# A change to a kernel

A Trainium2 kernel in raw Bass for eight cores. Each change is traced through the code before it is run; then its result is given, and at the end why.

## The inputs

From the reference program:

~~~python
D_MODEL = 1024
BATCH = 8
SEQ = 4096
DEPTH = 2
N_EVEN = (DEPTH + 1) // 2
N_ODD = DEPTH // 2
RMS_EPS = 1e-5
LN_EPS = 1e-5
D_FF = 4 * D_MODEL
GM_WIDTH = D_MODEL
GM_GROUPS = 8
GM_CH = GM_WIDTH // GM_GROUPS
GM_CHUNK = 128
SSM_D_INNER = D_MODEL
SSM_HEADDIM = 64
SSM_HEADS = SSM_D_INNER // SSM_HEADDIM
SSM_GROUPS = 4
SSM_STATE = 128
SSM_CONV = 4
SSD_CHUNK = 128
SSM_CONV_DIM = SSM_D_INNER + 2 * SSM_GROUPS * SSM_STATE
IN_EVEN = 2 * GM_WIDTH + SSM_D_INNER + SSM_CONV_DIM + SSM_HEADS
MIX_EVEN = GM_WIDTH + SSM_D_INNER
ATTN_HEADS = 16
ATTN_KV_HEADS = 2
ATTN_HEAD_DIM = 64
ATTN_WINDOW = 128
ATTN_BLOCK = ATTN_WINDOW
QKV_DIM = (ATTN_HEADS + 2 * ATTN_KV_HEADS) * ATTN_HEAD_DIM
kernel_name = "hybrid_gmlp_ssd_swa_sinks"
def setup_inputs(seed: int = 0) -> dict:
    key = jax.random.key(seed)
    ks = jax.random.split(key, 24)
    nrm = jax.random.normal
    f32 = jnp.float32
    dt0 = jnp.exp(jax.random.uniform(ks[10], (N_EVEN, SSM_HEADS), f32, np.log(1e-3), np.log(1e-1)))
    return {
        "x": nrm(ks[0], (BATCH, SEQ, D_MODEL), f32),
        "norm_mix_g": 1.0 + 0.02 * nrm(ks[1], (DEPTH, D_MODEL), f32),
        "norm_mlp_g": 1.0 + 0.02 * nrm(ks[2], (DEPTH, D_MODEL), f32),
        "final_norm_g": 1.0 + 0.02 * nrm(ks[3], (D_MODEL,), f32),
        "w_in_even": nrm(ks[4], (N_EVEN, D_MODEL, IN_EVEN), f32) * D_MODEL ** -0.5,
        "w_out_even": nrm(ks[5], (N_EVEN, MIX_EVEN, D_MODEL), f32) * MIX_EVEN ** -0.5,
        "gm_ln_g": 1.0 + 0.02 * nrm(ks[6], (N_EVEN, GM_WIDTH), f32),
        "gm_ln_b": 0.02 * nrm(ks[7], (N_EVEN, GM_WIDTH), f32),
        "gm_w_s": nrm(ks[8], (N_EVEN, GM_GROUPS, GM_CHUNK, GM_CHUNK), f32) * 0.5 * GM_CHUNK ** -0.5,
        "gm_b_s": 1.0 + 0.02 * nrm(ks[9], (N_EVEN, GM_GROUPS, GM_CHUNK), f32),
        "ssm_conv_w": nrm(ks[11], (N_EVEN, SSM_CONV, SSM_CONV_DIM), f32) * SSM_CONV ** -0.5,
        "ssm_conv_b": 0.02 * nrm(ks[12], (N_EVEN, SSM_CONV_DIM), f32),
        "ssm_dt_bias": dt0 + jnp.log(-jnp.expm1(-dt0)),
        "ssm_a_log": jnp.log(jax.random.uniform(ks[13], (N_EVEN, SSM_HEADS), f32, 1.0, 16.0)),
        "ssm_d": 1.0 + 0.1 * nrm(ks[14], (N_EVEN, SSM_HEADS), f32),
        "ssm_norm_g": 1.0 + 0.02 * nrm(ks[15], (N_EVEN, SSM_D_INNER), f32),
        "w_qkv": nrm(ks[16], (N_ODD, D_MODEL, QKV_DIM), f32) * D_MODEL ** -0.5,
        "b_qkv": 0.02 * nrm(ks[17], (N_ODD, QKV_DIM), f32),
        "w_o": nrm(ks[18], (N_ODD, ATTN_HEADS * ATTN_HEAD_DIM, D_MODEL), f32) * (ATTN_HEADS * ATTN_HEAD_DIM) ** -0.5,
        "b_o": 0.02 * nrm(ks[19], (N_ODD, D_MODEL), f32),
        "attn_sinks": 0.5 * nrm(ks[20], (N_ODD, ATTN_HEADS), f32),
        "w_up": nrm(ks[21], (DEPTH, D_MODEL, D_FF), f32) * D_MODEL ** -0.5,
        "w_down": nrm(ks[22], (DEPTH, D_FF, D_MODEL), f32) * D_FF ** -0.5,
    }
~~~

## The kernel

This version passes the check below. Parts that the changes do not touch are left out, as marked.

~~~python
import numpy as np
from contextlib import ExitStack
import concourse.bass as bass
import concourse.mybir as mybir
from concourse.bass_utils import run_bass_kernel_spmd
F32 = mybir.dt.float32
BF16 = mybir.dt.bfloat16
AF = mybir.ActivationFunctionType
ALU = mybir.AluOpType
AX = mybir.AxisListType
PP_GMIX0, PP_GMLP0, PP_GMIX1, PP_GMLP1 = 0, 8, 16, 24
PP_CONVW, PP_CONVB, PP_BQ, PP_BK, PP_NG, PP_LNG, PP_LNB = 32, 96, 112, 120, 121, 129, 137
NPP = 145
BC_GF, BC_BO, BC_BV, BC_DTB, BC_ALOG, BC_DSK, BC_SINK = 0, 1024, 2048, 2176, 2192, 2208, 2224
# ... lines 15 to 21 stand in the diff
    def __init__(self, nc, st, name, per, unit=1):
        self.sem = st.enter_context(nc.semaphore(name))
        self.per, self.unit, self.given = per, unit, 0
    def at(self, t, k=0):
        return self.sem, (t * self.per + k + 1) * self.unit
    def inc(self, t, k=0):
        assert self.given == t * self.per + k, (self.given, t, k)
        self.given += 1
        return self.sem, self.unit
# ... lines 31 to 41 left out
def plan():
    pts = []
    def add(name, side=0, first=(), last=()):
        pts.append([name, list(first), list(last), side])
    for oc in range(16):
        add("cv%d" % oc, 1 if oc >= 4 and oc not in (5, 8) else 0, [oc // 4] if oc % 4 == 0 else [], [oc // 4] if oc % 4 == 3 else [])
    for i in range(8):
        add("z%d" % i, 0, [M_Z + i // 4] if i % 4 == 0 else [], [M_Z + i // 4] if i % 4 == 3 else [])
    for i in range(8):
        add("u%d" % i, 0, [M_U + i // 4] if i % 4 == 0 else [], [M_U + i // 4] if i % 4 == 3 else [])
    for i in range(8):
        add("v%d" % i, 2 if i == 7 else 0, [M_V + i] if i < 2 else [], [M_V + i - 6] if i >= 6 else [])
    for g in range(8):
        add("gm%d" % g, 1 if g in (2, 5) else 0)
    for s in range(1, 5):
        for g in range(4):
            add("s%d%d" % (s, g), 0 if (s, g) in ((1, 0), (4, 3)) else 1)
    for tc in range(4):
        add("wo%d" % tc, 0, range(M_WOUT, M_WOUT + 4) if tc == 0 else [], range(M_WOUT, M_WOUT + 4) if tc == 3 else [])
    add("ab", 4)
    for u in range(64):
        b = mlp_unit(u)[1]
# ... lines 64 to 76 stand in the diff
        u += len(p[3])
    assert u == 64, u
    return pts
# ... lines 80 to 85 stand in the diff
SCALE_D = [4 * q + i for q in range(4) for i in range(2)]
SCALE_AT = {}
for b_ in SCALE_M:
    i_ = [i for i, p in enumerate(PTS) if b_ in p[1]][0] - 2
    SCALE_AT.setdefault(NAMES[i_] if i_ >= 0 else "start", []).append(b_)
TWICE_M = [M_WOUT, M_WOUT + 2] + [M_MLP + 4 * q + 2 + n for q in range(4) for n in range(2)] + [M_WO, M_WO + 1]
TWICE_D = [4 * q + 2 + n for q in range(4) for n in range(2)]
class Slots:
    def __init__(self, NT, nb, nw, twice):
        self.NT, self.nb, self.nw, self.twice = NT, nb, nw, twice
        self.casts, self.fills, self.keeps = [[] for _ in range(nw)], [[] for _ in range(nw)], [[] for _ in range(nw)]
        for i in range(NT * nb):
# ... lines 98 to 103 left out
    def is_kept(self, t, b):
        return t == (1 if b in self.twice else 0) and t + 1 < self.NT
    def slot(self, t, b):
        return (t * self.nb + b) % self.nw
    def cast(self, t, b):
        return self.casts[self.slot(t, b)].index((t, b))
    def fill(self, t, b):
        return self.fills[self.slot(t, b)].index((t, b))
    def keep(self, t, b):
        return self.keeps[self.slot(t, b)].index((t, b))
    def after(self, t, b):
        i = t * self.nb + b + self.nw
        return divmod(i, self.nb) if i < self.NT * self.nb else None
def norm_order(NT):
    seq = [("a", 0, c) for c in range(4)]
    for t in range(NT):
        seq += [("b", t, c) for c in range(4)] + [("c", t, c) for c in range(4)]
        if t + 1 < NT:
# ... lines 122 to 124 left out
def build(NT=8):
    nc = bass.Bass("TRN2", target_bir_lowering=False)
    st = ExitStack()
    nidx = norm_order(NT)
    slots_m = Slots(NT, NBM, NWM, TWICE_M)
    slots_d = Slots(NT, NBD, NWD, TWICE_D)
# ... lines 131 to 140 left out
    w_qkv_d = dram("w_qkv", [1024, 1280], F32, "ExternalInput")
# ... lines 142 to 148 left out
    wscr_m = dram("wscr_m", [NBM, 128, 4096], BF16, "Internal")
    wscr_d = dram("wscr_d", [NBD, 128, 4096], BF16, "Internal")
    def cut(ap2d):
        return ap2d.rearrange("(kc p) c -> p kc c", p=128)
    def mlp_blocks(l):
        out = []
        for q in range(4):
            for i in range(2):
                c = 1024 * q + 512 * i
                out.append(cut(w_up_d[l, :, c:c + 512]))
            for n in range(2):
                out.append(cut(w_down_d[l, 1024 * q:1024 * (q + 1), 512 * n:512 * (n + 1)]))
        return out
# ... lines 162 to 171 stand in the diff
    gain_m.update({b: 16 for b in (30, 31, 32)})
    h = [sb("h%d" % i, [128, 4, 1024], F32) for i in range(2)]
    yTm = sb("yTm", [128, 8, 512], BF16)
# ... lines 175 to 202 left out
    kT = sb("kT", [128, 640], BF16)
# ... lines 204 to 212 left out
    K = 1024
    SCR_BYTES = 60 * K
    scr = sb("scr", [128, SCR_BYTES // 2], BF16)
    def sview(off, shape, dt):
# ... lines 217 to 220 left out
        assert off % 4 == 0 and off + nb <= SCR_BYTES, (off, nb)
# ... lines 222 to 239 left out
    Eb = [yTm[:, 4 + 2 * i:6 + 2 * i, :].rearrange("p a b -> p (a b)").bitcast(F32) for i in range(2)]
# ... lines 241 to 243 left out
    qT = sview(0, [8, 512], BF16)
    aoT = sview(8 * K, [4, 8, 128], BF16)
# ... lines 246 to 256 left out
    def bank(b):
        return pairs[b // 2][:, (b % 2) * 512:(b % 2 + 1) * 512]
    def bank16(b):
        return pairs[b // 2][:].bitcast(BF16)[:, (b % 2) * 1024:(b % 2 + 1) * 1024]
    def ppc(c):
        return pp[:, c:c + 1]
# ... lines 263 to 285 left out
    gm_r = sig("gm_r", 1)
# ... lines 287 to 293 left out
    v_nyt = sig("v_nyt", 1)
    p_mu = [sig("p_mu%d" % i, 64) for i in range(2)]
    v_mu = [sig("v_mu0", 64), sig("v_mu1", 32)]
# ... lines 297 to 311 left out
    p_q = sig("p_q", 10)
# ... lines 313 to 316 left out
    p_wp = sig("p_wp", 8)
# ... lines 318 to 328 left out
    a_q = sig("a_q", 9)
    a_p = sig("a_p", 64)
    a_es = sig("a_es", 4)
    a_ao = sig("a_ao", 4)
# ... lines 333 to 350 left out
    v_v = sig("v_v", 1)
    v_mx = sig("v_mx", 32)
    v_nm = sig("v_nm", 32)
    v_pt = sig("v_pt", 32)
# ... lines 355 to 357 left out
    v_at = sig("v_at", 4)
    v_wp = sig("v_wp", 8)
# ... lines 360 to 366 left out
    g_bo = sig("g_bo", 4)
    def view_m(t, b):
        return ring_m[(t * NBM + b) % NWM][:, 0:8 * cols_m[b]].rearrange("p (k c) -> p k c", c=cols_m[b])
    def view_d(t, b):
        return ring_d[(t * NBD + b) % NWD][:].rearrange("p (k c) -> p k c", c=512)
    def ready_m(t, b):
        if t == 0 and b in SCALE_M:
            return m_scaled.at(SCALE_M.index(b))
        k = slots_m.slot(t, b)
        return m_cast[k].at(slots_m.cast(t, b)) if slots_m.is_cast(t, b) else m_fill[k].at(slots_m.fill(t, b))
    def ready_d(t, b):
        if t == 0 and b in SCALE_D:
            return d_scaled.at(SCALE_D.index(b))
# ... lines 380 to 385 left out
    def used_m(t, b):
        if b < M_V:
            return p_in.at(t, 4 * b + 3)
        if b < M_WOUT:
# ... lines 390 to 401 stand in the diff
    def heads(n):
        j, e = divmod(n % 8, 2)
        return n // 8, 8 * e + 2 * j, e
    def added(t, u, L):
        return v_mu[1].at(t, 8 * (u // 16) + u % 16 - 8) if L else v_mu[0].at(t, u)
    def hidden_free(t, u, L):
        q, r = divmod(u, 16)
        return a_hid[L].at(t, 8 * q + r) if r < 8 else added(t, u, L)
    def sync_program(sp):
# ... lines 411 to 418 left out
        def load_x(t, c):
            if c >= 2:
                sp.wait_ge(*v_ny.at(nidx["a", t, c - 2]))
# ... lines 422 to 431 left out
        def keep_m(t, b):
            if slots_m.is_kept(t, b):
                sp.wait_ge(*ready_m(t, b))
                k, n = slots_m.slot(t, b), 8 * cols_m[b]
# ... lines 436 to 441 left out
        def refill_m(t, b):
            nxt = slots_m.after(t, b)
            if nxt and not slots_m.is_cast(*nxt):
# ... lines 445 to 449 left out
                k, n = slots_m.slot(*nxt), 8 * cols_m[b2]
# ... lines 451 to 467 left out
        for t in range(NT):
# ... lines 469 to 490 left out
        for c in range(4):
            sp.wait_ge(*o_out[c].at(NT - 1))
    def pool_program(pool):
        pool.dma_start(out=view_m(0, 0), in_=blk_m[0]).then_inc(*m_cast[0].inc(0))
# ... lines 495 to 509 left out
        for b in range(1, NWM):
            pool.dma_start(out=view_m(0, b), in_=blk_m[b]).then_inc(*m_cast[b].inc(0))
# ... lines 512 to 521 left out
        def cast_m(t, b):
            nxt = slots_m.after(t, b)
            if nxt and slots_m.is_cast(*nxt):
# ... lines 525 to 527 left out
                pool.dma_start(out=view_m(*nxt), in_=blk_m[nxt[1]]).then_inc(*m_cast[slots_m.slot(*nxt)].inc(slots_m.cast(*nxt)))
# ... lines 529 to 535 left out
        def pt(t, name):
            for b in LAST[name]:
                cast_m(t, b)
            if t == 0 and name == "tl0":
                for b in range(NWD):
                    pool.dma_start(out=view_d(0, b), in_=blk_d[b]).then_inc(*d_cast[b].inc(0))
            if t:
                for u in SIDE[name]:
                    side(t - 1, u)
                if name == "tl4":
                    final(t - 1, 3)
# ... lines 547 to 552 left out
        def rsqrt(out, in_, n, eps):
            pool.tensor_scalar(out=in_, in0=in_, scalar1=eps, scalar2=None, op0=ALU.add).then_inc(*g_eps.inc(g_eps.given))
            pool.wait_ge(*g_eps.at(g_eps.given - 1))
            return pool.tensor_tensor(out=out, in0=in_, in1=mhalf[:, 0:n], op=ALU.pow)
        def norm_r(q, t, c):
            i = nidx[q, t, c]
            pool.wait_ge(*a_nsq.at(i))
            rsqrt(nrs[:, i % 4:i % 4 + 1], nss[:, i % 4:i % 4 + 1], 1, 1024.0 * EPS).then_inc(*g_nrs.inc(i))
# ... lines 561 to 566 left out
        for c in range(4):
            norm_r("a", 0, c)
        for t in range(NT):
            for name in NAMES:
# ... lines 571 to 574 left out
                elif name in ("wo1", "wo2", "wo3", "ab"):
                    norm_r("b", t, 3 if name == "ab" else int(name[2]) - 1)
                elif name in ("b60", "b62", "b63"):
                    norm_r("c", t, int(name[1:]) // 2 - 30 if name != "b63" else 2)
                elif name[0] == "g":
# ... lines 580 to 583 left out
                elif name[0] == "s":
# ... lines 585 to 604 left out
                elif name == "wo0":
                    groups_r(t, 3)
                elif name == "bd":
                    norm_r("c", t, 3)
                    if t == 0:
                        pool.wait_ge(*c_in[5].at(0))
                    for c in range(4):
                        pool.wait_ge(*v_ny.at(nidx["c", t, c]))
                        pool.tensor_tensor(out=h[t % 2][:, c, :], in0=h[t % 2][:, c, :], in1=bcv(BC_BO, 1024), op=ALU.add).then_inc(*g_bo.inc(t, c))
# ... lines 614 to 621 stand in the diff
                    pool.tensor_copy(out=vtok[:, 0, :], in_=vtok[:, 4, :]).then_inc(*g_kv.inc(t, 1))
                pt(t, name)
        for u in range(64):
            side(NT - 1, u)
        final(NT - 1, 3)
    def tensor_program(pe):
        pe.wait_ge(*set_pool.at(2))
        def norm_t(q, t, c, free=None):
            i = nidx[q, t, c]
            pe.wait_ge(*v_ny.at(i))
            if free:
                pe.wait_ge(*free)
            if i >= 2:
                pe.wait_ge(*v_nyt.at(i - 2))
            for j in range(8):
                m = pe.transpose(out=bank16(3 if q == "a" else 4 + i % 2)[:, j * 128:(j + 1) * 128], in_=ys[i % 2][:, j * 128:(j + 1) * 128], identity=ident_bf[:])
            m.then_inc(*p_nt.inc(i))
        def unit(t, u, L):
            q, blk, what = mlp_unit(u)
# ... lines 641 to 652 stand in the diff
            if u == mlp_first_unit(blk):
                pe.wait_ge(*ready)
            yT = yTd if L else yTm
            if u == 0:
                pe.wait_ge(*v_nyt.at(nidx["d" if L else "b", t, 3]))
# ... lines 658 to 664 left out
            m.then_inc(*p_mu[L].inc(t, u))
        def pt(t, name):
            if t:
                for u in SIDE[name]:
                    unit(t - 1, u, 1)
        for c in range(4):
            norm_t("a", 0, c, free=v_nyt.at(c - 1) if c else None)
        for t in range(NT):
            for oc in range(16):
                w = view_m(t, M_XBC + oc // 4)
                if oc % 4 == 0:
                    pe.wait_ge(*ready_m(t, M_XBC + oc // 4))
                if oc == 0:
                    pe.wait_ge(*v_nyt.at(nidx["a", t, 3]))
                if oc >= 4:
# ... lines 680 to 686 stand in the diff
                if oc == 10:
                    if t:
                        pe.wait_ge(*v_nyt.at(nidx["d", t - 1, 3]))
                    else:
                        pe.wait_ge(*set_dve.at(1))
                        pe.wait_ge(*v_nyt.at(nidx["a", 0, 3]))
                    for tc in range(4):
# ... lines 694 to 700 stand in the diff
                n, tc = divmod(i, 4)
                w = view_m(t, M_Z + n)
                if tc == 0:
                    pe.wait_ge(*ready_m(t, M_Z + n))
# ... lines 705 to 709 left out
                for k in range(8):
                    m = pe.matmul(bank(i % 4), lhsT=yTm[:, k, tc * 128:(tc + 1) * 128], rhs=w[:, k, :], start=k == 0, stop=k == 7)
# ... lines 712 to 722 left out
                elif i < 6:
# ... lines 724 to 740 left out
            for i in range(8):
                w = view_m(t, M_U + i // 4)
                if i % 4 == 0:
                    pe.wait_ge(*ready_m(t, M_U + i // 4))
                pe.wait_ge(*(a_z.at(t, 4 + i) if i < 4 else a_u.at(t, i - 4)))
                for k in range(8):
                    m = pe.matmul(bank(i % 4), lhsT=w[:, k, (i % 4) * 128:(i % 4 + 1) * 128], rhs=yTm[:, k, :], start=k == 0, stop=k == 7)
# ... lines 748 to 760 left out
            for i in range(8):
                tc, n = divmod(i, 2)
                w = view_m(t, M_V + n)
                if tc == 0:
                    pe.wait_ge(*ready_m(t, M_V + n))
                pe.wait_ge(*(a_u.at(t, 4 + i) if i < 4 else a_v.at(t, i - 4)))
                for k in range(8):
                    m = pe.matmul(bank(i % 4), lhsT=yTm[:, k, tc * 128:(tc + 1) * 128], rhs=w[:, k, :], start=k == 0, stop=k == 7)
# ... lines 769 to 845 left out
            for tc in range(4):
                for n in range(2):
                    if tc == 0:
                        for k in range(2):
                            pe.wait_ge(*ready_m(t, M_WOUT + 2 * n + k))
# ... lines 851 to 854 left out
                    elif i == 2:
                        pe.wait_ge(*v_t.at(t, 10))
                    elif i >= 3:
                        pe.wait_ge(*v_wo.at(t, i - 3))
                    pe.wait_ge(*v_mb.at(t, tc))
                    for k in range(16):
                        w = view_m(t, M_WOUT + 2 * n + k // 8)
# ... lines 862 to 866 left out
                if tc:
                    norm_t("b", t, tc - 1, free=v_pa.at(t, 3))
                pt(t, "wo%d" % tc)
            pt(t, "ab")
            norm_t("b", t, 3)
            for u in range(64):
                unit(t, u, 0)
                if u in (61, 63):
                    norm_t("c", t, (u - 61) // 2)
                pt(t, "b%d" % u)
            pt(t, "bc")
# ... lines 878 to 914 stand in the diff
                    cs = slice(tc * 128, (tc + 1) * 128)
# ... lines 916 to 923 stand in the diff
                if n >= 2:
                    i = n - 2
                    tc, hd, e = heads(i)
                    pe.wait_ge(*v_pt.at(t, i))
                    if i % 8 == 0:
                        pe.wait_ge(*(v_at.at(t, tc - 1) if tc else v_nyt.at(nidx["c", t, 3])))
                    for x in range(2):
                        for hf in range(2):
                            m = pe.matmul(pairs[2][:, (hd + x) * 64:(hd + x + 1) * 64], lhsT=PT[i % 2][:, 2 * x + hf, :], rhs=vtok[:, tc + hf, e * 64:(e + 1) * 64], start=hf == 0, stop=hf == 1)
                    m.then_inc(*p_pv.inc(t, i))
# ... lines 934 to 943 stand in the diff
                        pe.wait_ge(*v_nyt.at(nidx["a", t + 1, i // 8]))
                    for e in range(2):
                        for hf in range(2):
                            m = pe.transpose(out=bank16(2 + i % 2)[:, (2 * e + hf) * 128:(2 * e + hf + 1) * 128], in_=Pb[i % 2][:, e, hf * 128:(hf + 1) * 128], identity=ident_bf[:])
# ... lines 948 to 977 stand in the diff
            unit(NT - 1, u, 1)
    def scalar_program(act):
        act.wait_ge(*c_in[1].at(0))
        act.activation(out=aneg[:], in_=bcv(BC_ALOG, 16), func=AF.Exp).then_inc(*set_act.inc(0))
        def norm_sq(q, t, c):
            i = nidx[q, t, c]
            if q == "a":
                act.wait_ge(*(x_in[c % 2].at(t - 1, c // 2) if t else x0_in[c].at(0)))
                src = xs[c % 2] if t else h[0][:, c, :]
            else:
                act.wait_ge(*(v_wo.at(t, 2 * c + 1) if q == "b" else v_mu[0].at(t, 57 + 2 * c) if q == "c" else v_wp.at(t, 2 * c + 1)))
                src = h[t % 2][:, c, :]
            if i >= 2:
                act.wait_ge(*p_nt.at(i - 2))
            act.activation(out=ys[i % 2][:], in_=src, func=AF.Square, accum_out=nss[:, i % 4:i % 4 + 1]).then_inc(*a_nsq.inc(i))
        def unit(t, u, L):
            q, blk, what = mlp_unit(u)
            if what[0] == "up":
                bk = bank(6 + u % 2 if L else u % 4)
                if L:
                    act.wait_ge(*p_mu[1].at(t, u))
                    act.activation(out=bk, in_=bk, func=AF.Relu).then_inc(*a_rl.inc(t, 8 * q + what[1]))
                    act.wait_ge(*a_rl.at(t, 8 * q + what[1]))
                else:
                    act.wait_ge(*v_mu[0].at(t, u))
                act.activation(out=hid[:, what[1], :], in_=bk, func=AF.Square).then_inc(*a_hid[L].inc(t, 8 * q + what[1]))
            elif L and q == 3 and what[2] == 1:
                tc = what[1]
                act.wait_ge(*added(t, u, 1))
# ... lines 1007 to 1010 left out
        def pt(t, name):
            if t:
                for u in late + SIDE[name][:-1]:
                    unit(t - 1, u, 1)
                late[:] = SIDE[name][-1:]
        for c in range(4):
            norm_sq("a", 0, c)
        act.wait_ge(*set_dve.at(0))
        for t in range(NT):
            def conv_in(oc):
# ... lines 1021 to 1023 left out
                act.activation(out=acc[oc % 4], in_=bank(oc % 4), func=AF.Identity, bias=ppc(PP_CONVB + oc), scale=ppc(PP_CONVW + 48 + oc)).then_inc(*a_cv.inc(t, oc))
# ... lines 1025 to 1036 left out
            for i in range(8):
# ... lines 1038 to 1043 left out
                elif i < 6:
# ... lines 1045 to 1047 left out
            for i in range(8):
                if i == 0:
                    if t == 0:
                        act.wait_ge(*gm_r.at(7))
# ... lines 1052 to 1054 left out
                    act.activation(out=dts[:, 3, :], in_=dts[:, 2, :], func=AF.Ln, bias=1.0).then_inc(*a_dt.inc(t, 1))
# ... lines 1056 to 1069 left out
            def exps(tc, g):
# ... lines 1071 to 1076 left out
                for hh in range(4):
                    c = tc * 16 + 4 * g + hh
                    a = act.activation(out=Eb[g % 2][:, hh * 128:(hh + 1) * 128], in_=bank(1)[:, hh * 128:(hh + 1) * 128], func=AF.Exp, bias=dts[:, 10, c:c + 1])
# ... lines 1080 to 1109 left out
            for tc in range(4):
                if tc == 1:
                    normed(3)
                if tc:
                    norm_sq("b", t, tc - 1)
                pt(t, "wo%d" % tc)
            norm_sq("b", t, 3)
            pt(t, "ab")
            for u in range(64):
                unit(t, u, 0)
                if u in (59, 61, 63):
                    norm_sq("c", t, (u - 59) // 2)
                pt(t, "b%d" % u)
# ... lines 1123 to 1137 stand in the diff
                    sl = ast[:, tc % 2]
                    act.wait_ge(*v_nm.at(t, n))
                    if n >= 2:
                        act.wait_ge(*p_pt.at(t, n - 2))
                    for i in range(2):
                        act.activation(out=Pb[n % 2][:, i, :], in_=bank(n % 2)[:, i * 256:(i + 1) * 256], func=AF.Exp, bias=sl[:, 1, hd + i:hd + i + 1], scale=0.125, accum_out=sl[:, 2, hd + i:hd + i + 1]).then_inc(*a_p.inc(t, 2 * n + i))
# ... lines 1144 to 1147 left out
                if n >= 11 and n % 8 == 3:
                    tc = n // 8 - 1
                    act.wait_ge(*p_ao.at(t, tc))
# ... lines 1151 to 1163 stand in the diff
    def vector_program(dve):
        dve.wait_ge(*c_in[0].at(0))
        dve.wait_ge(*c_in[1].at(0))
# ... lines 1167 to 1175 left out
        for hd in range(16):
            dve.tensor_scalar(out=identD[:, hd, :], in0=ident_f, scalar1=bcv(BC_DSK + hd, 1), scalar2=None, op0=ALU.mult)
        def norm_y(q, t, c):
            i = nidx[q, t, c]
            src = xs[c % 2] if q == "a" and t else h[t % 2][:, c, :]
            dve.wait_ge(*g_nrs.at(i))
            dve.tensor_scalar(out=ys[i % 2][:], in0=src, scalar1=nrs[:, i % 4:i % 4 + 1], scalar2=None, op0=ALU.mult).then_inc(*v_ny.inc(i))
        def norm_e(q, t, c):
            i = nidx[q, t, c]
            dve.wait_ge(*p_nt.at(i))
            yT = yTd if q == "d" else yTm
            dve.tensor_copy(out=yT[:, :, c * 128:(c + 1) * 128], in_=bank16(3 if q == "a" else 4 + i % 2).rearrange("p (j t) -> p j t", t=128)).then_inc(*v_nyt.inc(i))
# ... lines 1188 to 1191 left out
        def scale_m(b):
            dve.wait_ge(*m_cast[b % NWM].at(b // NWM))
            scale(view_m(0, b), gain_m[b], m_scaled.inc(SCALE_M.index(b)))
        def scale_d(b):
            dve.wait_ge(*d_cast[b % NWD].at(b // NWD))
            scale(view_d(0, b), 24, d_scaled.inc(SCALE_D.index(b)))
# ... lines 1198 to 1200 left out
        def unit(t, u, L):
# ... lines 1202 to 1210 left out
            dve.wait_ge(*p_mu[L].at(t, u))
            if what[0] == "up":
                dve.tensor_scalar(out=bk, in0=bk, scalar1=0.0, scalar2=None, op0=ALU.max).then_inc(*v_mu[L].inc(t, u))
            else:
                if r == 8:
                    dve.wait_ge(*(added(t, 16 * q - 1, L) if q else v_wp.at(t, 7) if L else v_wo.at(t, 7)))
                hv = h[t % 2][:, what[1], what[2] * 512:(what[2] + 1) * 512]
                dve.tensor_tensor(out=hv, in0=bk, in1=hv, op=ALU.add).then_inc(*v_mu[L].inc(t, 8 * q + r - 8 if L else u))
# ... lines 1219 to 1221 left out
        def pt(t, name):
            if t == 0:
                for b in SCALE_AT.get(name, ()):
                    scale_m(b)
            if t == 1 and name == "cv0":
                scale_d(0)
            if t:
                for u in late + SIDE[name][:-1]:
                    unit(t - 1, u, 1)
                late[:] = SIDE[name][-1:]
                if name == "tl4":
                    final(t - 1, 3)
        for c in range(4):
            norm_y("a", 0, c)
            if c:
                norm_e("a", 0, c - 1)
        norm_e("a", 0, 3)
        pt(0, "start")
        for t in range(NT):
            for oc in range(16):
# ... lines 1242 to 1245 left out
                dve.tensor_tensor(out=a_[:, 0:3], in0=a_[:, 0:3], in1=corr[:, oc, :], op=ALU.add).then_inc(*v_cv.inc(t, 4 * oc))
                dve.tensor_copy(out=tails[:, oc, :], in_=bk[:, 509:512]).then_inc(*v_tl.inc(t, oc))
                for i in range(1, 4):
                    dve.wait_ge(*v_cv.at(t, 4 * oc + i - 1))
                    dve.scalar_tensor_tensor(out=a_[:, i:512], in0=bk[:, 0:512 - i], scalar=ppc(PP_CONVW + (3 - i) * 16 + oc), in1=a_[:, i:512], op0=ALU.mult, op1=ALU.add).then_inc(*v_cv.inc(t, 4 * oc + i))
# ... lines 1251 to 1255 left out
                if oc == 12:
                    dve.wait_ge(*p_dt.at(t))
                    dve.tensor_tensor(out=dts[:, 0, :].rearrange("p (c h) -> p c h", h=16), in0=bank(5)[:, 0:64].rearrange("p (c h) -> p c h", h=16), in1=bcv(BC_DTB, 16).unsqueeze(1).to_broadcast([128, 4, 16]), op=ALU.add).then_inc(*v_dt.inc(t, 0))
                if oc == 13:
# ... lines 1260 to 1265 stand in the diff
                def tap(k, n):
                    return pp[:, PP_CONVW + 16 * k:PP_CONVW + 16 * (k + 1)].unsqueeze(2).to_broadcast([128, 16, n])
                if i == 0:
# ... lines 1269 to 1272 left out
                if i == 1:
                    dve.wait_ge(*v_co.at(t, 1))
                    dve.tensor_tensor(out=corr[:, :, 0:2], in0=corr[:, :, 0:2], in1=corr1[:, :, 0:2], op=ALU.add).then_inc(*v_co.inc(t, 2))
                    dve.tensor_tensor(out=corr1[:, :, 2:3], in0=tails[:, :, 2:3], in1=tap(2, 1), op=ALU.mult).then_inc(*v_co.inc(t, 3))
                if i == 2:
                    dve.wait_ge(*v_co.at(t, 3))
                    dve.tensor_tensor(out=corr[:, :, 0:1], in0=corr[:, :, 0:1], in1=corr1[:, :, 2:3], op=ALU.add).then_inc(*v_co.inc(t, 4))
# ... lines 1280 to 1283 left out
                if t == 0 and i == 6:
                    dve.wait_ge(*c_in[3].at(0))
                    for g in range(8):
                        dve.wait_ge(*gm_rs.at(g | 3))
                        dve.scalar_tensor_tensor(out=gmR[:, g, :], in0=bank(6 + g // 4)[:, (g % 4) * 128:(g % 4 + 1) * 128], scalar=ppc(PP_LNB + g), in1=bs_f[:, g * 128:(g + 1) * 128], op0=ALU.mult, op1=ALU.add).then_inc(*gm_r.inc(g))
# ... lines 1289 to 1291 left out
            for i in range(8):
                if i == 0:
                    dve.wait_ge(*a_dt.at(t, 1))
                    dve.scalar_tensor_tensor(out=dts[:, 4, :], in0=dts[:, 0, :], scalar=0.0, in1=dts[:, 3, :], op0=ALU.max, op1=ALU.add).then_inc(*v_dt.inc(t, 2))
# ... lines 1296 to 1321 left out
            for i in range(8):
# ... lines 1323 to 1329 left out
                elif tc:
# ... lines 1331 to 1342 left out
            for g in range(8):
# ... lines 1344 to 1346 left out
                dve.scalar_tensor_tensor(out=acc[g % 2].rearrange("p (c t) -> p c t", t=128), in0=bank(4 + g % 2).rearrange("p (c t) -> p c t", t=128), scalar=ppc(PP_LNG + g), in1=gmR[:, g, :].unsqueeze(1).to_broadcast([128, 4, 128]), op0=ALU.mult, op1=ALU.add).then_inc(*v_gm.inc(t, g))
# ... lines 1348 to 1353 left out
            for s in range(1, 5):
                tc = s - 1
                y_ = t1[tc % 2]
                for g in range(4):
# ... lines 1358 to 1365 left out
                    if g == 2:
                        dve.wait_ge(*v_t.at(t, 3 * tc))
                        dve.wait_ge(*p_y.at(t, tc))
                        dve.tensor_tensor(out=y_, in0=pairs[1][:], in1=y_, op=ALU.add).then_inc(*v_t.inc(t, 3 * tc + 1))
                        dve.wait_ge(*v_t.at(t, 3 * tc + 1))
                        dve.tensor_tensor(out=y_, in0=y_, in1=sz[:, tc, :], op=ALU.mult).then_inc(*v_t.inc(t, 3 * tc + 2))
                    if g == 3:
                        dve.wait_ge(*p_s.at(t, tc))
                        dve.wait_ge(*g_pm.at(t, tc))
                        dve.tensor_tensor(out=prevT[:], in0=pairs[2][:], in1=prevT[:], op=ALU.add).then_inc(*v_pa.inc(t, tc))
# ... lines 1376 to 1380 left out
            for tc in range(4):
                if tc:
                    norm_y("b", t, tc - 1)
                for n in range(2):
                    dve.wait_ge(*p_wo.at(t, 2 * tc + n))
                    hv = h[t % 2][:, tc, n * 512:(n + 1) * 512]
                    dve.tensor_tensor(out=hv, in0=bank((0, 1, 3)[(2 * tc + n) % 3]), in1=hv, op=ALU.add).then_inc(*v_wo.inc(t, 2 * tc + n))
                    if tc == 1 and n == 1:
                        mixed(3)
                if tc:
                    norm_e("b", t, tc - 1)
                pt(t, "wo%d" % tc)
            norm_y("b", t, 3)
            pt(t, "ab")
            norm_e("b", t, 3)
            for u in range(64):
                unit(t, u, 0)
                if u in (60, 62):
                    norm_y("c", t, u // 2 - 30)
                if u == 62:
                    norm_e("c", t, 0)
                pt(t, "b%d" % u)
            norm_y("c", t, 2)
            norm_e("c", t, 1)
            pt(t, "bc")
            norm_y("c", t, 3)
# ... lines 1407 to 1419 stand in the diff
                    sl = ast[:, tc % 2]
                    dve.wait_ge(*p_sc.at(t, n))
                    dve.tensor_reduce(out=sl[:, 0, hd:hd + 2], in_=bank(n % 2).rearrange("p (e s) -> p e s", s=256), axis=AX.X, op=ALU.max).then_inc(*v_mx.inc(t, n))
                    dve.wait_ge(*v_mx.at(t, n))
                    dve.scalar_tensor_tensor(out=sl[:, 1, hd:hd + 2], in0=sl[:, 0, hd:hd + 2], scalar=-0.125, in1=negsink[:, hd:hd + 2], op0=ALU.mult, op1=ALU.min).then_inc(*v_nm.inc(t, n))
                if n >= 8 and n % 8 == 0:
                    tc = n // 8 - 1
                    dve.wait_ge(*v_nm.at(t, n - 1))
                    dve.tensor_tensor(out=ast[:, tc % 2, 3, :], in0=bcv(BC_SINK, 16), in1=ast[:, tc % 2, 1, :], op=ALU.add).then_inc(*v_sk.inc(t, tc))
                if 0 <= n - 1 < 32:
# ... lines 1430 to 1433 left out
                    dve.tensor_copy(out=PT[i % 2], in_=bank16(2 + i % 2)[:, 0:512].rearrange("p (a b) -> p a b", b=128)).then_inc(*v_pt.inc(t, i))
                if n >= 9 and n % 8 == 1:
# ... lines 1436 to 1438 left out
                    dve.wait_ge(*a_p.at(t, 16 * tc + 15))
                    dve.tensor_tensor(out=sl[:, 5, :], in0=sl[:, 4, :], in1=sl[:, 2, :], op=ALU.add).then_inc(*v_sm.inc(t, tc))
                    dve.wait_ge(*v_sm.at(t, tc))
                    dve.reciprocal(out=sl[:, 5, :], in_=sl[:, 5, :]).then_inc(*v_rc.inc(t, tc))
                    dve.wait_ge(*v_rc.at(t, tc))
                    dve.wait_ge(*p_pv.at(t, 8 * tc + 7))
# ... lines 1445 to 1468 stand in the diff
        for u in range(64):
            unit(NT - 1, u, 1)
        final(NT - 1, 3)
# ... lines 1472 to 1479 left out
def _host_inputs(inp):
    f = lambda k: np.ascontiguousarray(np.asarray(inp[k], dtype=np.float32))
    col = lambda v: np.ascontiguousarray(v.reshape(-1, 128).T)
    pairs = np.concatenate([np.arange(64) + 64 * hd for j in range(8) for hd in (j, j + 8)])
# ... lines 1484 to 1492 left out
    assert pp.shape == (128, NPP), pp.shape
# ... lines 1494 to 1497 left out
    assert bc.shape == (1, NBC), bc.shape
# ... lines 1499 to 1505 left out
def kernel(**inputs):
    x = np.asarray(inputs["x"], dtype=np.float32)
    shared = _host_inputs(inputs)
    nc = build(NT=8)
# ... lines 1510 to 1516 left out
~~~

## The check

Each version is built for the chip and then run in the instruction-level simulator with its race detector on. The run must end, and the outputs must be finite and agree with the reference within bounds. A version can fail by a data race, a semaphore race, a deadlock, NaN or inf, wrong values, a read of memory that it has not written, or a refusal by the build. The simulator fills memory that was never written with NaN and refuses most reads of bytes that still belong to an earlier tile.

## Change 1, to the kernel above

~~~diff
--- before.py
+++ after.py
@@ -15,7 +15,7 @@
 NBC = 2240
 EPS = 1e-5
 NEG = -1e30
-M_XBC, M_Z, M_U, M_V, M_WOUT, M_MLP, M_QKV, M_WO, NBM = 0, 4, 6, 8, 10, 14, 30, 33, 35
+M_XBC, M_Z, M_U, M_V, M_WOUT, M_MLP, M_KV, M_Q, M_WO, NBM = 0, 4, 6, 8, 10, 14, 30, 31, 33, 35
 NBD = 16
 NWM, NWD = 4, 2
 class Sig:
@@ -64,13 +64,18 @@
         add("b%d" % u, 0, [M_MLP + b] if u == mlp_first_unit(b) else [], [M_MLP + b] if u == mlp_last_unit(b) else [])
     add("bc", 2)
     add("bd", 2)
-    for i in range(8):
-        add("q%d" % i, 0, [M_QKV + i // 4] if i % 4 == 0 else [], [M_QKV + i // 4] if i % 4 == 3 else [])
-    add("kv", 0, [M_QKV + 2], [M_QKV + 2])
+    def q(i):
+        add("q%d" % i, 0, [M_Q + i // 4] if i % 4 == 0 else [], [M_Q + i // 4] if i % 4 == 3 else [])
+    add("kv", 0, [M_KV], [M_KV])
+    q(0)
+    q(1)
     for n in range(34):
-        add("at%d" % n, 1 if n < 32 and n % 4 else 0)
+        tl = n >= 13 and n % 8 in (5, 6)
+        add("at%d" % n, 0 if n < 7 or tl else 2 if n == 32 else 1, [M_WO, M_WO + 1] if n == 13 else [])
+        if n < 6:
+            q(n + 2)
     for i in range(5):
-        add("tl%d" % i, 1 if i < 4 else 0, [M_WO, M_WO + 1] if i == 0 else [], [M_WO, M_WO + 1] if i == 3 else [])
+        add("tl%d" % i, (2, 2, 0, 2, 0)[i], [], [M_WO, M_WO + 1] if i == 2 else [])
     u = 0
     for p in pts:
         p[3] = list(range(u, u + p[3]))
@@ -80,6 +85,9 @@
 PTS = plan()
 NAMES = [p[0] for p in PTS]
 SIDE = {p[0]: p[3] for p in PTS}
+NEXT_Q = SIDE["at7"][0]
+NEXT_WO = [SIDE[n][0] for n in ("at15", "at23", "at31", "tl3")]
+assert all(u % 2 == 0 for u in NEXT_WO + [NEXT_Q])
 FIRST = {p[0]: p[1] for p in PTS}
 LAST = {p[0]: p[2] for p in PTS}
 SCALE_M = sorted(list(range(0, 10)) + [11, 13] + [M_MLP + 4 * q + i for q in range(4) for i in range(2)] + [30, 31, 32])
@@ -162,10 +170,10 @@
     blk_m = [cut(w_in_d[:, c:c + 512]) for c in (3072, 3584, 4096, 4608, 2048, 2560, 0, 512, 1024, 1536)]
     blk_m += [cut(w_out_d[1024 * k:1024 * (k + 1), 512 * n:512 * (n + 1)]) for n in range(2) for k in range(2)]
     blk_m += mlp_blocks(0)
-    blk_m += [cut(w_qkv_d[:, 0:512]), cut(w_qkv_d[:, 512:1024]), cut(w_qkv_d[:, 1024:1280])]
+    blk_m += [cut(w_qkv_d[:, 1024:1280]), cut(w_qkv_d[:, 0:512]), cut(w_qkv_d[:, 512:1024])]
     blk_m += [cut(w_o_d[:, 512 * n:512 * (n + 1)]) for n in range(2)]
     blk_d = mlp_blocks(1)
-    cols_m = [512] * 32 + [256, 512, 512]
+    cols_m = [512] * 30 + [256] + [512] * 4
     gain_m = {b: 0 for b in range(10)}
     gain_m.update({11: 32, 13: 32})
     gain_m.update({M_MLP + b: 8 for b in SCALE_D})
@@ -390,12 +398,12 @@
             return p_in.at(t, 38 + b - M_V)
         if b < M_MLP:
             return p_wo.at(t, 6 + (b - M_WOUT) // 2)
-        if b < M_QKV:
+        if b < M_KV:
             return p_mu[0].at(t, mlp_last_unit(b - M_MLP))
-        if b < M_QKV + 2:
-            return p_q.at(t, 4 * (b - M_QKV) + 3)
-        if b == M_QKV + 2:
-            return p_q.at(t, 9)
+        if b == M_KV:
+            return p_q.at(t, 1)
+        if b < M_WO:
+            return p_q.at(t, 2 + 4 * (b - M_Q) + 3)
         return p_wp.at(t, 6 + b - M_WO)
     def used_d(t, b):
         return p_mu[1].at(t, mlp_last_unit(b))
@@ -614,8 +622,8 @@
                 elif name[:2] == "at" and int(name[2:]) % 8 == 4:
                     if t + 1 < NT:
                         norm_r("a", t + 1, int(name[2:]) // 8)
-                elif name[:2] == "tl" and name != "tl0":
-                    norm_r("d", t, int(name[2]) - 1)
+                elif name in ("at32", "tl0", "tl1", "tl4"):
+                    norm_r("d", t, ("at32", "tl0", "tl1", "tl4").index(name))
                 if name == "tl0":
                     pool.wait_ge(*p_pv.at(t, 31))
                     pool.tensor_copy(out=kT[:, 0:128], in_=kT[:, 512:640]).then_inc(*g_kv.inc(t, 0))
@@ -641,12 +649,14 @@
             r = u % 16
             if L:
                 w, ready, bk = view_d(t, blk), ready_d(t, blk), bank(6 + u % 2)
-                if u >= 2:
+                if t + 1 < NT and u - u % 2 == NEXT_Q:
+                    pe.wait_ge(*a_q.at(t + 1, 7 + u % 2))
+                elif t + 1 < NT and u - u % 2 in NEXT_WO:
+                    pe.wait_ge(*v_wp.at(t + 1, 2 * NEXT_WO.index(u - u % 2) + u % 2))
+                elif u >= 2:
                     pe.wait_ge(*hidden_free(t, u - 2, 1))
-                elif t:
-                    pe.wait_ge(*added(t - 1, 62 + u, 1))
-                elif u == 0:
-                    pe.wait_ge(*gm_r.at(7))
+                else:
+                    pe.wait_ge(*(added(t - 1, 62 + u, 1) if t else v_wp.at(0, 6 + u)))
             else:
                 w, ready, bk = view_m(t, M_MLP + blk), ready_m(t, M_MLP + blk), bank(u % 4)
                 pe.wait_ge(*(hidden_free(t, u - 4, 0) if u >= 4 else v_wo.at(t, 7)))
@@ -680,7 +690,7 @@
                     pe.wait_ge(*v_cv.at(t, 4 * (oc - 4) + 3))
                     pe.wait_ge(*v_tl.at(t, oc - 4))
                 elif t:
-                    pe.wait_ge(*v_wp.at(t - 1, 4 + oc))
+                    pe.wait_ge(*(a_p.at(t - 1, 61), a_p.at(t - 1, 63), v_pt.at(t - 1, 30), a_ao.at(t - 1, 3))[oc])
                 for k in range(8):
                     m = pe.matmul(bank(oc % 4), lhsT=w[:, k, (oc % 4) * 128:(oc % 4 + 1) * 128], rhs=yTm[:, k, :], start=k == 0, stop=k == 7)
                 m.then_inc(*p_in.inc(t, oc))
@@ -694,7 +704,7 @@
                         for k in range(8):
                             m = pe.matmul(bank(5)[:, tc * 16:(tc + 1) * 16], lhsT=yTm[:, k, tc * 128:(tc + 1) * 128], rhs=wdt[:, k, :], start=k == 0, stop=k == 7)
                     m.then_inc(*p_dt.inc(t))
-                if t and oc == 1:
+                if t and oc == 2:
                     norm_t("d", t - 1, 3)
                 pt(t, "cv%d" % oc)
             for i in range(8):
@@ -878,37 +888,52 @@
             norm_t("c", t, 2)
             pt(t, "bd")
             norm_t("c", t, 3)
-            for i in range(8):
-                w = view_m(t, M_QKV + i // 4)
-                if i % 4 == 0:
-                    pe.wait_ge(*ready_m(t, M_QKV + i // 4))
-                if i == 0:
-                    pe.wait_ge(*v_nyt.at(nidx["c", t, 3]))
-                pe.wait_ge(*(v_mu[0].at(t, 60 + i) if i < 4 else a_q.at(t, i - 4)))
-                for k in range(8):
-                    m = pe.matmul(bank(i % 4), lhsT=w[:, k, (i % 4) * 128:(i % 4 + 1) * 128], rhs=yTm[:, k, :], start=k == 0, stop=k == 7)
-                m.then_inc(*p_q.inc(t, i))
-                pt(t, "q%d" % i)
-            w = view_m(t, M_QKV + 2)
-            pe.wait_ge(*ready_m(t, M_QKV + 2))
-            pe.wait_ge(*a_q.at(t, 4))
+            w = view_m(t, M_KV)
+            pe.wait_ge(*ready_m(t, M_KV))
+            pe.wait_ge(*v_nyt.at(nidx["c", t, 3]))
+            pe.wait_ge(*v_mu[0].at(t, 60))
             for k in range(8):
                 m = pe.matmul(bank(0), lhsT=w[:, k, 0:128], rhs=yTm[:, k, :], start=k == 0, stop=k == 7)
-            m.then_inc(*p_q.inc(t, 8))
-            pe.wait_ge(*a_q.at(t, 5))
+            m.then_inc(*p_q.inc(t, 0))
+            pe.wait_ge(*v_mu[0].at(t, 61))
             for tc in range(4):
                 for k in range(8):
                     m = pe.matmul(bank(1)[:, tc * 128:(tc + 1) * 128], lhsT=yTm[:, k, tc * 128:(tc + 1) * 128], rhs=w[:, k, 128:256], start=k == 0, stop=k == 7)
-            m.then_inc(*p_q.inc(t, 9))
+            m.then_inc(*p_q.inc(t, 1))
             pt(t, "kv")
+            def query(i):
+                w = view_m(t, M_Q + i // 4)
+                if i % 4 == 0:
+                    pe.wait_ge(*ready_m(t, M_Q + i // 4))
+                if i >= 2:
+                    pe.wait_ge(*a_q.at(t, i - 1))
+                else:
+                    pe.wait_ge(*(hidden_free(t - 1, NEXT_Q - 2 + i, 1) if t else gm_r.at(7)))
+                for k in range(8):
+                    m = pe.matmul(bank(6 + i % 2), lhsT=w[:, k, (i % 4) * 128:(i % 4 + 1) * 128], rhs=yTm[:, k, :], start=k == 0, stop=k == 7)
+                m.then_inc(*p_q.inc(t, 2 + i))
+                pt(t, "q%d" % i)
+            def project(tc, n):
+                w = view_m(t, M_WO + n)
+                if tc == 0:
+                    pe.wait_ge(*ready_m(t, M_WO + n))
+                if n == 0:
+                    pe.wait_ge(*a_ao.at(t, tc))
+                if t:
+                    pe.wait_ge(*hidden_free(t - 1, NEXT_WO[tc] - 2 + n, 1))
+                else:
+                    pe.wait_ge(*(v_wp.at(0, 2 * (tc - 1) + n) if tc else a_q.at(0, 7 + n)))
+                for k in range(8):
+                    m = pe.matmul(bank(6 + n), lhsT=aoT[:, tc, k, :], rhs=w[:, k, :], start=k == 0, stop=k == 7)
+                m.then_inc(*p_wp.inc(t, 2 * tc + n))
             def heads_t(tc):
                 pe.wait_ge(*v_at.at(t, tc))
                 pe.wait_ge(*v_pt.at(t, 8 * tc + 9 if tc < 3 else 31))
                 for j in range(8):
                     m = pe.transpose(out=bank16(3)[:, j * 128:(j + 1) * 128], in_=attn[tc % 2][:, j * 128:(j + 1) * 128], identity=ident_bf[:])
                 m.then_inc(*p_ao.inc(t, tc))
-            pe.wait_ge(*a_q.at(t, 8))
-            pe.wait_ge(*v_v.at(t))
+            query(0)
+            query(1)
             for n in range(34):
                 if n < 32:
                     tc, hd, e = heads(n)
@@ -916,8 +941,12 @@
                     bk = bank(n % 2)
                     if n >= 2:
                         pe.wait_ge(*a_p.at(t, 2 * (n - 2) + 1))
+                    else:
+                        pe.wait_ge(*(v_v.at(t) if n else a_q.at(t, 0)))
                     mk = maskb0 if t == 0 and tc == 0 else maskb
                     pe.matmul(bk.rearrange("p (a b) -> p a b", b=256), lhsT=ident_bf[:], rhs=mk[:].unsqueeze(1).to_broadcast([128, 2, 256]), start=True, stop=False)
+                    if tc == 0:
+                        pe.wait_ge(*a_q.at(t, hd - 8 * e + 2))
                     for i in range(2):
                         m = pe.matmul(bk[:, i * 256:(i + 1) * 256], lhsT=qT[64 * e:64 * e + 64, hd - 8 * e + i, cs], rhs=kT[64 * e:64 * e + 64, tc * 128:tc * 128 + 256], start=False, stop=i == 1)
                     m.then_inc(*p_sc.inc(t, n))
@@ -934,10 +963,7 @@
                 if 0 <= n - 1 < 32:
                     i = n - 1
                     pe.wait_ge(*a_p.at(t, 2 * i + 1))
-                    if i >= 2:
-                        pe.wait_ge(*v_pt.at(t, i - 2))
-                    else:
-                        pe.wait_ge(*a_q.at(t, 6 + i))
+                    pe.wait_ge(*(v_pt.at(t, i - 2) if i >= 2 else v_mu[0].at(t, 62 + i)))
                     if i % 8 == 3 and i > 8:
                         pe.wait_ge(*a_ao.at(t, i // 8 - 1))
                     if i % 8 == 7 and t + 1 < NT:
@@ -948,30 +974,21 @@
                     m.then_inc(*p_pt.inc(t, i))
                 if n >= 11 and n % 8 == 3:
                     heads_t(n // 8 - 1)
+                if n >= 13 and n % 8 in (5, 6):
+                    project(n // 8 - 1, n % 8 - 5)
                 if n % 8 == 7 and t + 1 < NT:
                     norm_t("a", t + 1, n // 8, free=v_pt.at(t, n - 2))
                 pt(t, "at%d" % n)
+                if n < 6:
+                    query(n + 2)
             for i in range(5):
-                if i < 4:
-                    for n in range(2):
-                        if i == 0:
-                            pe.wait_ge(*ready_m(t, M_WO + n))
-                        w = view_m(t, M_WO + n)
-                        x = 2 * i + n
-                        pe.wait_ge(*a_ao.at(t, i))
-                        if x < 2:
-                            pe.wait_ge(*a_p.at(t, 2 * (30 + x) + 1))
-                        elif x < 4:
-                            pe.wait_ge(*(v_pt.at(t, 31) if x == 2 else a_ao.at(t, 3)))
-                        else:
-                            pe.wait_ge(*v_wp.at(t, x - 4))
-                        for k in range(8):
-                            m = pe.matmul(bank(x % 4), lhsT=aoT[:, i, k, :], rhs=w[:, k, :], start=k == 0, stop=k == 7)
-                        m.then_inc(*p_wp.inc(t, x))
                 if i == 0:
                     heads_t(3)
-                if i >= 2:
-                    norm_t("d", t, i - 2, free=v_at.at(t, 3))
+                if i == 2:
+                    project(3, 0)
+                    project(3, 1)
+                if 1 <= i <= 3:
+                    norm_t("d", t, i - 1, free=v_at.at(t, 3))
                 pt(t, "tl%d" % i)
         norm_t("d", NT - 1, 3)
         for u in range(64):
@@ -1123,15 +1140,17 @@
             pt(t, "bc")
             norm_sq("c", t, 3)
             pt(t, "bd")
-            for i in range(8):
-                act.wait_ge(*p_q.at(t, i))
-                act.activation(out=qT[:, i, :], in_=bank(i % 4), func=AF.Identity, bias=ppc(PP_BQ + i)).then_inc(*a_q.inc(t, i))
-                pt(t, "q%d" % i)
-            act.wait_ge(*p_q.at(t, 8))
+            act.wait_ge(*p_q.at(t, 0))
             if t:
                 act.wait_ge(*g_kv.at(t - 1, 0))
-            act.activation(out=kT[:, 128:640], in_=bank(0), func=AF.Identity, bias=ppc(PP_BK)).then_inc(*a_q.inc(t, 8))
+            act.activation(out=kT[:, 128:640], in_=bank(0), func=AF.Identity, bias=ppc(PP_BK)).then_inc(*a_q.inc(t, 0))
             pt(t, "kv")
+            def query(i):
+                act.wait_ge(*p_q.at(t, 2 + i))
+                act.activation(out=qT[:, i, :], in_=bank(6 + i % 2), func=AF.Identity, bias=ppc(PP_BQ + i)).then_inc(*a_q.inc(t, 1 + i))
+                pt(t, "q%d" % i)
+            query(0)
+            query(1)
             for n in range(34):
                 if n < 32:
                     tc, hd, _ = heads(n)
@@ -1151,13 +1170,19 @@
                     act.activation(out=aoT[:, tc, :, :], in_=bank16(3).rearrange("p (j t) -> p j t", t=128), func=AF.Copy).then_inc(*a_ao.inc(t, tc))
                 if n % 8 == 4 and t + 1 < NT:
                     norm_sq("a", t + 1, n // 8)
+                if n in (30, 33):
+                    norm_sq("d", t, n // 33)
                 pt(t, "at%d" % n)
+                if n < 6:
+                    query(n + 2)
             for i in range(5):
                 if i == 0:
                     act.wait_ge(*p_ao.at(t, 3))
                     act.activation(out=aoT[:, 3, :, :], in_=bank16(3).rearrange("p (j t) -> p j t", t=128), func=AF.Copy).then_inc(*a_ao.inc(t, 3))
-                if i:
-                    norm_sq("d", t, i - 1)
+                if i == 1:
+                    norm_sq("d", t, 2)
+                if i == 4:
+                    norm_sq("d", t, 3)
                 pt(t, "tl%d" % i)
         for u in late + list(range(64)):
             unit(NT - 1, u, 1)
@@ -1260,6 +1285,8 @@
                     dve.wait_ge(*v_dt.at(t, 0))
                     dve.scalar_tensor_tensor(out=dts[:, 1, :], in0=dts[:, 0, :], scalar=-1.0, in1=dts[:, 0, :], op0=ALU.mult, op1=ALU.max).then_inc(*v_dt.inc(t, 1))
                 if t and oc == 0:
+                    norm_y("d", t - 1, 3)
+                if t and oc == 2:
                     norm_e("d", t - 1, 3)
                 pt(t, "cv%d" % oc)
             for i in range(8):
@@ -1407,13 +1434,19 @@
             norm_e("c", t, 2)
             pt(t, "bd")
             norm_e("c", t, 3)
-            for i in range(8):
-                pt(t, "q%d" % i)
-            dve.wait_ge(*p_q.at(t, 9))
+            dve.wait_ge(*p_q.at(t, 1))
             if t:
                 dve.wait_ge(*g_kv.at(t - 1, 1))
             dve.tensor_tensor(out=vtok[:, 1:5, :], in0=bank(1).rearrange("p (c d) -> p c d", d=128), in1=bcv(BC_BV, 128).unsqueeze(1).to_broadcast([128, 4, 128]), op=ALU.add).then_inc(*v_v.inc(t))
             pt(t, "kv")
+            pt(t, "q0")
+            pt(t, "q1")
+            def project(tc, n):
+                dve.wait_ge(*p_wp.at(t, 2 * tc + n))
+                if n == 0:
+                    dve.wait_ge(*g_bo.at(t, tc))
+                hv = h[t % 2][:, tc, n * 512:(n + 1) * 512]
+                dve.tensor_tensor(out=hv, in0=bank(6 + n), in1=hv, op=ALU.add).then_inc(*v_wp.inc(t, 2 * tc + n))
             for n in range(34):
                 if n < 32:
                     tc, hd, _ = heads(n)
@@ -1445,24 +1478,30 @@
                     if tc >= 2:
                         dve.wait_ge(*p_ao.at(t, tc - 2))
                     dve.tensor_tensor(out=hs(attn[tc % 2]), in0=hs(pairs[2][:]), in1=bc16(sl[:, 5, :]), op=ALU.mult).then_inc(*v_at.inc(t, tc))
+                if n >= 14 and n % 8 in (6, 7):
+                    project(n // 8 - 1, n % 8 - 6)
                 if n % 8 == 6 and t + 1 < NT:
                     norm_y("a", t + 1, n // 8)
                 if n % 8 == 7 and t + 1 < NT:
                     norm_e("a", t + 1, n // 8)
+                if n == 33:
+                    norm_y("d", t, 0)
                 pt(t, "at%d" % n)
+                if n < 6:
+                    pt(t, "q%d" % (n + 2))
             for i in range(5):
-                if i < 4:
-                    for n in range(2):
-                        dve.wait_ge(*p_wp.at(t, 2 * i + n))
-                        if n == 0:
-                            dve.wait_ge(*g_bo.at(t, i))
-                        hv = h[t % 2][:, i, n * 512:(n + 1) * 512]
-                        dve.tensor_tensor(out=hv, in0=bank((2 * i + n) % 4), in1=hv, op=ALU.add).then_inc(*v_wp.inc(t, 2 * i + n))
+                if i == 0:
+                    norm_y("d", t, 1)
+                if i == 2:
+                    norm_y("d", t, 2)
+                if 2 <= i <= 3:
+                    project(3, i - 2)
                 if i >= 2:
+                    if t and i == 2:
+                        dve.wait_ge(*p_mu[1].at(t - 1, 55))
                     norm_e("d", t, i - 2)
-                if i:
-                    norm_y("d", t, i - 1)
                 pt(t, "tl%d" % i)
+        norm_y("d", NT - 1, 3)
         norm_e("d", NT - 1, 3)
         if NT == 1:
             scale_d(0)
~~~

### Trace

1. Hunks in order.
- Constants: the projection blocks become M_KV=30, M_Q=31..32, M_WO=33..34.
- `plan`: kv comes first, q2..q7 are interleaved with at0..at5, side units move, and M_WO spans at13..tl2.
- NEXT_Q and NEXT_WO are new. `blk_m`, `cols_m` and `used_m` are reordered.
- Pool: `norm_r("d")` moves to at32, tl0, tl1, tl4.
- PE: bank 6/7 waits in `unit`, conv bank waits, `norm_t("d",3)` at cv2, kv on banks 0/1, `query` and `project` on banks 6/7, and new waits for scores and transposes.
- ACT: a_q is renumbered, and `norm_sq("d")` moves to n=30, n=33, tl1, tl4.
- DVE: `project` is interleaved, `norm_y/norm_e("d")` move, and a wait on `p_mu[1].at(t-1,55)` is added.

2. Unit count. The cv steps give 10 (12 minus 5 and 8), v7 gives 2, gm 2, s 14, ab 4, bc 2 and bd 2, so 36 precede attention. at7..at33 is 27 steps, minus 13, 14, 21, 22, 29, 30, plus one extra at 32: 22. The tl steps give 6. The total is 64, so `assert u == 64` holds. at7=36, at12=41, at15=42, at20=47, at23=48, at28=53, at31=54, at32=55,56, at33=57, tl0=58,59, tl1=60,61, tl3=62,63. NEXT_Q=36 and NEXT_WO=[42,48,54,62], all even. ab still ends at unit 31, a quarter boundary, before layer 0 takes `hid`.

3. Weights. `cols_m` has 30+1+4=35 entries, and block 30 has 256 columns, matching `w_qkv_d[:, 1024:1280]`. `used_m` gives p_q 1 for block 30, 5 for 31 and 9 for 32; `query(3)` and `query(7)` increment 5 and 9. SCALE_AT puts 30 at bc, 31 at bd and 32 at q3. DVE runs `pt("q3")` after n=1, and PE needs block 32 at `query(4)` after n=2. Block 34 reuses the slot of block 30, freed at kv, and is first read at n=13. The slot order is monotone. Some SP lines are left out.

4. Is each a_q and p_q increment in order? ACT gives 0 (kT) then 1+i; PE gives 0, 1, then 2+i. Both match the periods 9 and 10. Score n reads qT rows 2j and 2j+1 and waits a_q 2j+2, which is query 2j+1. For n=2 that is query 3, issued after at1; for n=6 it is query 7, issued after at5. Neither is needed before it is issued. For n>=8 the wait of n=6 covers all rows.

5. kT and vtok. Score 0 waits a_q 0, and ACT waited `g_kv.at(t-1,0)` before it, so the carried columns are covered. Score 1 waits v_v, which frees bank 1. PV needs v_pt, which DVE issues after v_v on its strict FIFO. Both operands are covered.

6. Banks 6/7 at the queries. For t>0, `query(0)` waits hidden_free of 34 and `query(1)` of 35, both a_hid. ACT holds 35 in `late` after bd and runs it in `pt("kv")`, before its `query(0)`. Later queries wait a_q i-1, the previous read of the same bank. Unit 36 waits a_q 7 (query 6, bank 6) and 37 waits a_q 8. For t=0, gm_r 7 covers the setup use.

7. Could the projections deadlock against `late`? `project(0,1)` at n=14 waits unit 41's add, which DVE runs in pt at13; DVE's own `project(0,0)` comes at n=14 and PE issued that at n=13. `project(1,1)` at n=22 waits unit 47, run at at21. `project(2,1)` at n=30 waits a_hid of 53, run by ACT at at29. `project(3,1)` waits unit 61's add, which DVE runs in pt tl2. Before that point DVE needs only p_wp 6, p_mu 55, p_nt d0 and g_nrs d2, and PE issues its part of these before `project(3,1)`. Units 42, 48, 54 and 62 and their odd partners wait v_wp 0..7, which DVE issues at n=14,15,22,23,30,31, tl2, tl3. No cycle forms.

8. Tile 0: `project(0,n)` waits a_q 7+n, the later ones the previous v_wp. Unit 0/1 of tile 0 waits v_wp 6/7. For later tiles units 0/1 wait the adds of 62/63, which themselves followed v_wp 6/7.

9. Norm order. Every engine does a(t+1) 0..3 before d0. `norm_sq` d0 at n=30 waits p_nt a2 (PE n=23) and v_wp 1. d1 at n=33 waits p_nt a3 (n=31) and v_wp 3. d2 at tl1 waits p_nt d0 (PE tl1) and v_wp 5. d3 at tl4 waits p_nt d1 (tl2) and v_wp 7. Pool d0 at at32 feeds DVE n=33, tl0 feeds tl0, tl1 feeds tl2, and tl4 feeds cv0. PE d3 at cv2 waits v_ny from cv0; DVE evacuates in its cv2. The `ys` and four-deep `nss`/`nrs` rings are protected by p_nt i-2.

10. yTd: `norm_e("d",t,0)` at tl2 overwrites what layer-1 up units of t-1 read. The last such unit is 55, issued in at32, and `dve.wait_ge(*p_mu[1].at(t - 1, 55))` closes it. yTm: norm_e a0 at n=7 waits p_nt, whose transposes follow `query(7)` on PE; the Trainium skill's TensorE page says matmuls complete in program order, so the query reads are finished.

11. Conv banks for the next tile. Bank 0 was last read by exps of score 30 (a_p 61), bank 1 by score 31 (a_p 63), bank 2 by v_pt 30, bank 3 by a_ao 3. DVE's maxima on banks 0/1 precede those exps through v_nm. norm a3 in bank 3 was released before transpose 31. Transposes 0/1 wait v_mu[0] 62/63, the users of banks 2/3, and kv waits 60/61. Banks 4/5 for d wait v_at 3, and dt at cv10 waits v_nyt d3.

12. Scratch. aoT is read at tl2 by `project(3, .)`. Could the next tile's ACT write `xcT` over it? `xcT` follows p_in of cv0, issued after those matmuls on PE, so it is ordered even with the v_wp wait gone.

13. Final units. DVE and ACT run 63 in pt tl4, before `final(t-1,3)`. Pool does its side(62) and side(63) at tl3. The bodies of `side` and `final` are left out; ACT's 57, 59, 61 run at tl0, tl1, tl2, with no printed wait on a later Pool step.

14. Weighing. No fault was found. The riskiest new access is `project` and `query` sharing banks 6/7 with the side units; it is closed by `pe.wait_ge(*hidden_free(t - 1, NEXT_WO[tc] - 2 + n, 1))` together with the hidden_free and a_q waits in `query` and the v_wp and a_q waits in `unit`. The remaining doubt lies in unprinted SP and Pool lines. The forecast is a pass.

Verdict before the run: it passes the check (chance of passing: 87 in 100).

### Result

The version passed the check.

## Why change 1 passed

A near version deadlocked:

~~~text
DeadlockException: Deadlock detected!
simulate(): machine quiescent with 5 timeline(s) still parked — deadlock:
  Core 0: PE waits for DVE, DVE waits for PE.
  Core 0: PE is stuck at I-5783 (EventSemaphore, just before kernel.py:927): v_mu1 (Sem153) is 29 and must be >= 30. DVE I-33223 (TensorTensor, kernel.py:1243) would add 1, but comes 3 instructions after I-33220, where DVE is stuck; 226 more instructions would add to it.
  Core 0: DVE is stuck at I-33220 (EventSemaphore, just before kernel.py:1212): p_nt (Sem148) is 33 and must be >= 34. PE I-5802 (Matmult, kernel.py:645) would add 1, but comes 19 instructions after I-5783, where PE is stuck; 94 more instructions would add to it.
[cut]
~~~

From that version to this one:

~~~diff
--- before.py
+++ after.py
@@ -1497,8 +1497,8 @@
                 if 2 <= i <= 3:
                     project(3, i - 2)
-                if 1 <= i <= 3:
-                    if t and i == 1:
+                if i >= 2:
+                    if t and i == 2:
                         dve.wait_ge(*p_mu[1].at(t - 1, 55))
-                    norm_e("d", t, i - 1)
+                    norm_e("d", t, i - 2)
                 pt(t, "tl%d" % i)
         norm_y("d", NT - 1, 3)
~~~

The tightest place is `tl2`, where PE and DVE each wait for the other's work. PE issues `project(3, 1)` before `norm_t("d", t, 1)`, and for t > 0 `project(3, 1)` waits `hidden_free(t - 1, 61, 1)`, the add of unit 61. SIDE["tl1"] is [60, 61], so DVE keeps 61 in `late` and adds it in `pt(t, "tl2")`. DVE must therefore reach that `pt` without needing PE's d1 transposes. `norm_e("d", t, i - 2)` ensures this: at i == 2 it waits for d0 only, which PE issued at `tl1`.

The near version had `norm_e("d", t, i - 1)`, so DVE waited for d1 at i == 2, before that `pt`. The numbers fit. Unit 61 has v_mu1 index 8*3 + 13 - 8 = 29, so PE needs 30 and sees 29. In the norm order d1 of t = 1 has index 33, so DVE needs p_nt 34 and sees 33. DVE's missing add comes 3 instructions after its stuck wait, and PE's d1 transpose comes after its own stuck wait. The rule is in the code and the message: neither in-order stream can pass a wait whose only increment stands behind the other's wait.

On a chip. No chip run of this version is shown, and a pass in the simulator leaves that open.

The trace in hindsight. The forecast was right. Step 7 decided it: it traced `project(3,1)` to unit 61's add in DVE's `pt` tl2, and listed what DVE needs before that point as "p_wp 6, p_mu 55, p_nt d0 and g_nrs d2". That list leaves out `g_bo.at(t, 3)`, which `project(3, 0)` waits for on DVE and which Pool issues at `bd`, and unit 61's own p_mu. Neither closes a cycle: Pool's adds do not depend on the tail, and PE issues unit 61 at `tl1`. The near version differs by putting p_nt d1 into the list. Step 14 named the bank 6/7 reuse as the riskiest access rather than this order, though the wait it quoted is the one PE was stuck on.

Two statements above are inexact, without effect on the verdict. Step 7 says that DVE needs "only" four waits, but omits those just named. Step 3 says that block 34 is first read at n=13; `project(0, 0)` reads block 33 there, and `project(0, 1)` first reads block 34 at n=14. Steps 3, 12 and 13 lean partly on left-out SP, `xcT` and `side`/`final` lines; the pass settles those doubts for the simulator only.

To carry over. When a change interleaves PE work that waits for a deferred vector add with transposes that the vector engine evacuates, list for each step every wait that DVE meets before the deferred add, and check that whatever each of them needs from PE, directly or through another engine, is issued before PE's own wait on that add.
